# A change to a kernel

A Trainium2 kernel in raw Bass. Each change is traced through the code before it is run; then its result is given, and at the end why.

## The inputs

From the reference program:

~~~python
D_MODEL = 1024
BATCH = 1
SEQ = 1024
DEPTH = 1
D_MIX = D_MODEL
D_SGU = D_MIX // 2
SGU_GROUPS = 4
SGU_GROUP_DIM = D_SGU // SGU_GROUPS
CHUNK = 128
N_HEADS = 8
HEAD_DIM = (D_MIX - D_SGU) // N_HEADS
N_KV_HEADS = 2
GQA_GROUP = N_HEADS // N_KV_HEADS
ROT_DIM = HEAD_DIM // 4
ROPE_THETA = 500000.0
IDX_HEADS = 8
IDX_DIM = 64
TOPK_MAX = 256
Q_BLOCK = 128
D_FF = 4 * D_MODEL
EPS = 1e-6
COL_SIZES = (D_SGU, D_SGU,
             N_HEADS * HEAD_DIM,
             N_KV_HEADS * HEAD_DIM,
             N_KV_HEADS * HEAD_DIM,
             IDX_HEADS * IDX_DIM,
             IDX_DIM,
             IDX_HEADS)
D_IN = sum(COL_SIZES)
_first_inputs = first_inputs
_narrow_inputs = first_inputs
RWKV_WIDTH = D_MODEL // 2
RWKV_HEAD = 64
RWKV_HEADS = RWKV_WIDTH // RWKV_HEAD
DECAY_LORA = 64
AAA_LORA = 64
GATE_LORA = 128
LNX_EPS = 64e-5
DECAY_SCALE = math.exp(-0.5)
SSM_WIDTH = D_MODEL // 2
SSM_GROUP = 16
SSM_GROUPS = SSM_WIDTH // SSM_GROUP
SSM_STATE = 64
def setup_inputs(seed=0):
    out = dict(first_inputs(seed))
    for name, value in second_inputs(seed + 1).items():
        if name != "x":
            out[name + "_2"] = value
    return out
def setup_inputs(seed=0):
    import zlib
    import numpy as np
    out = dict(_drawn_inputs(seed))
    spreads = {}
    factors = {}
    for name, (base, spread) in spreads.items():
        noise = np.random.default_rng([zlib.crc32(name.encode()), seed]).standard_normal(out[name].shape)
        drawn = base * np.exp(spread * noise) if base else spread * noise
        out[name] = __import__('jax').numpy.asarray(drawn.astype(out[name].dtype))
    for name, factor in factors.items():
        out[name] = (out[name] * factor).astype(out[name].dtype)
    return out
~~~

## The kernel

This version passes the check below. Parts that the changes do not touch are left out, as marked.

~~~python
from contextlib import ExitStack, nullcontext
import numpy as np
import concourse.bass as bass
from concourse import mybir
P = 128
S = 1024
D = 1024
HALF = 512
KT = D // P
NT = S // P
D_SGU = 512
HEADS = 8
HD = 64
# ... lines 14 to 19 left out
SHIFT_TILES = 14
GATE_TILES = 16
SSM_TILES = 16
# ... lines 23 to 37 left out
COLS = [
# ... lines 39 to 44 left out
COL_AT = {}
# ... lines 46 to 61 left out
        self.sem = nc.alloc_semaphore(name) if ctx is None else ctx.enter_context(nc.semaphore(name))
# ... lines 63 to 66 left out
    def __init__(self, of, base, every=1):
        self.sem, self.of, self.base, self.every = of.sem, of, base, every
    def at(self, count):
        return self.of.n + self.base + self.every * count
class Core:
    def __init__(self, nc, ctx, dram):
        self.nc, self.ctx, self.dram = nc, ctx, dram
        self.names, self.shared, self.passing = {}, {}, None
        self.ring_order, self.ring_turn = [], 0
        self.psum = ctx.enter_context(nc.psum_tensor("psum", [P, 8, HALF], F32))
        self.ring = self.sbuf(ctx, "weight_ring", [P, RING, KT * P])
        self.cols = self.sbuf(ctx, "cols", [P, N_COLS])
# ... lines 79 to 89 left out
        self.acc_free = self.flag("acc_free")
        self.posted = self.flag("posted")
# ... lines 92 to 101 left out
        self.pe_done = self.flag("pe_done")
        self.load_done = self.flag("load_done")
# ... lines 104 to 114 left out
    def pair(self, ctx, name, shape):
# ... lines 116 to 133 left out
        at = COL_AT[name][0] + t
        return self.cols[:, at:at + n]
    def const(self, name):
        at, n = CONST_AT[name]
        return self.consts[:, at:at + n]
class Chain:
    def __init__(self, eng, of):
        self.eng, self.of, self.n = eng, of, of.n
# ... lines 142 to 151 left out
    sem, value = chain
# ... lines 153 to 161 left out
def prefetch(sp, K, after, used0, total):
    if after is None:
        return
    weights, cols = after
# ... lines 166 to 169 left out
def rms_norm(nc, K, ctx, src, tiles, out, gain, bias=None, add=None, size=None, eps="eps",
             side=None, store=None):
    size = size or tiles * P
    with ExitStack() as ctx:
        sq = K.sbuf(ctx, "squares", [P, 2, S])
        odd = K.sbuf(ctx, "odd_squares", [P, S])
# ... lines 176 to 180 left out
        with nc.Block(no_gpsimd_drain=True) as block:
            if side or store is not None:
                @block.sync
                def _(sp):
                    if side:
                        sp.dma_start(side[0], side[1]).then_inc(K.load_done.sem, 16)
# ... lines 187 to 277 left out
def opening(nc, K, x, of, cos, sin, room, w_val):
    LATER = 2 * KT
    FIRST_BY_PE, ALTERNATE = KT + 1, 3
    psum = K.psum
    with ExitStack() as ctx:
# ... lines 283 to 285 left out
        part, row, sq = room[:, 0, :], room[0:1, 1, :], room[:, 2:4, :]
# ... lines 287 to 297 left out
        _, after = K.turn_of_ring()
        by_pe = [s for s in range(FIRST_BY_PE, LATER) if (s - FIRST_BY_PE) % 2 == 0 or s > FIRST_BY_PE + 2 * (ALTERNATE - 1)]
        by_dve = [s for s in range(LATER) if s not in by_pe]
        at = {}
# ... lines 302 to 308 left out
        with nc.Block(no_gpsimd_drain=True) as block:
            @block.sync
            def _(sp):
                sp.dma_start(K.cols[:], K.dram["cols"]).then_inc(K.setup.sem, 16)
                sp.dma_start(K.consts[:], K.dram["consts"]).then_inc(K.setup.sem, 16)
                sp.dma_start(pos_i[:], K.dram["positions"].broadcast_to([P, S])).then_inc(K.load_done.sem, 16)
# ... lines 315 to 317 left out
                for s in range(LATER):
                    if s >= RING:
                        wait_emptied(sp, s - RING)
                    sp.dma_start(K.ring[:, s % RING, :], K.dram["w_ada"][s]).then_inc(K.slab_loaded[s % RING].sem, 16)
                sp.dma_start(w_val, K.dram["w_val"]).then_inc(w_val_landed.sem, 16)
                weights, cols = after
                for slot in range(RING):
                    wait_emptied(sp, LATER - RING + slot)
                    sp.dma_start(K.ring[:, slot, 0:cols], weights[slot]).then_inc(K.slab_loaded[slot].sem, 16)
            @block.tensor
            def _(pe):
                def add_to_row(standing, moving, first, last):
                    for h in range(2):
                        mm = pe.matmul(psum[0:1, 2 + h, :], standing, moving[:, h * HALF:(h + 1) * HALF], start=first,
                                       stop=last)
                        if last:
                            mm.then_inc(K.pe_done.sem, 1)
# ... lines 335 to 355 left out
                mm.then_inc(K.pe_done.sem, 1)
# ... lines 357 to 365 left out
                mm.then_inc(K.pe_done.sem, 1)
                K.stay_busy(pe, 0, 14)
            @block.vector
            def _(dve):
# ... lines 370 to 390 left out
                dve.tensor_copy(rows_again.rearrange("p (a i) -> p a i", i=16),
                                K.const("ident")[0:16, 0:16].unsqueeze(1).broadcast_to([16, 8, 16])).then_inc(rows_ready, 1)
# ... lines 393 to 407 left out
                dve.wait_ge(K.pe_done.sem, pe0 + 1)
                c.step(dve.tensor_tensor(out=K.mod[:, 0:KT], in0=psum[:, 6, 0:KT], in1=K.col("b_ada", 0, KT), op=ALU.add))
                dve.wait_ge(K.pe_done.sem, pe0 + 4)
# ... lines 411 to 419 left out
            def _(act):
# ... lines 421 to 423 left out
                act.sem_inc(K.acc_free.sem, 2)
                act.sem_inc(K.posted.sem, 2)
# ... lines 426 to 443 left out
                for h in range(2):
                    act.wait_ge(K.pe_done.sem, pe0 + 2 + h)
                    act.activation(row[:, h * HALF:(h + 1) * HALF], psum[0:1, 2 + h, :], ACT.Copy).then_inc(row_kept.sem, 1)
# ... lines 447 to 456 left out
SIGNED = 2
# ... lines 458 to 466 left out
TURN = 16
# ... lines 468 to 473 left out
def rotate_and_score(nc, K, x, parts, rot, cos, sin, packed, partner, score, val, w_idx, w_val, bits):
    N = 10
    weights = [K.dram["w_rot"][t] for t in ROT_ORDER]
    high, low = parts
    psum = K.psum
    used0, loaded0 = K.slab_used.n + RING, [f.n for f in K.slab_loaded]
    ahead, after = K.turn_of_ring()
# ... lines 481 to 485 left out
    with ExitStack() as ctx:
# ... lines 487 to 514 left out
        with nc.Block(no_gpsimd_drain=True) as block:
            @block.sync
            def _(sp):
# ... lines 518 to 520 left out
                def load_mod(q):
                    if q < FIRST_BY_RING:
                        if q >= 4:
                            sp.wait_ge(mod_added.sem, mod_added.n + q - 3)
                        sp.dma_start(slots[q % 4], K.dram["w_ada"][2 * KT + q]).then_inc(landed[q % 4].sem, 16)
# ... lines 526 to 531 left out
                    sp.dma_start(K.ring[:, slot, :], K.dram["w_ada"][2 * KT + q]).then_inc(K.slab_loaded[slot].sem, 16)
# ... lines 533 to 547 left out
            def _(pe):
                def score_pair(p):
# ... lines 550 to 553 left out
                    for i in (2 * p, 2 * p + 1):
                        b, h = steps[i]
                        rows, n = slice((h % 2) * HD, (h % 2 + 1) * HD), (b + 1) * P
# ... lines 557 to 571 left out
                for t in range(N):
                    pe.wait_ge(K.slab_split.sem, split0 + t + 1)
                    if t >= 2:
                        pe.wait_ge(K.acc_free.sem, kept0 + t - 1)
# ... lines 576 to 591 left out
            def _(act):
# ... lines 593 to 609 left out
                for t in range(N):
# ... lines 611 to 616 left out
                    act.activation(rot[:, t, :], two(2 * (t % 2)), ACT.Copy).then_inc(K.acc_free.sem, 1)
# ... lines 618 to 620 left out
            def _(pool):
                def pack(t):
                    at = 2 * TURN * GROUPS[group_of[t]].index(t)
                    pool.wait_ge(K.acc_free.sem, kept0 + t + 1)
# ... lines 625 to 656 left out
            def _(dve):
# ... lines 658 to 661 left out
                def rotate(g):
                    tiles = GROUPS[g]
                    rows, other = slice(0, 2 * TURN * len(tiles)), partner
                    dve.wait_ge(rows_packed, 32 * (tiles[-1] + 1))
                    dve.stream_shuffle(other[rows], packed[rows, :], PARTNER).then_inc(swapped, 1)
                    dve.wait_ge(swapped, g + 1)
                    dve.tensor_tensor(out=packed[rows, :], in0=packed[rows, :], in1=cos[rows, :], op=ALU.mult).then_inc(times_cos, 1)
                    dve.tensor_tensor(out=other[rows], in0=other[rows], in1=sin[rows, :], op=ALU.mult).then_inc(times_sin, 1)
                    dve.wait_ge(times_cos, g + 1)
                    dve.wait_ge(times_sin, g + 1)
                    dve.tensor_tensor(out=packed[rows, :], in0=packed[rows, :], in1=other[rows], op=ALU.subtract).then_inc(rotated, 1)
# ... lines 673 to 742 left out
def select_and_gate(nc, K, parts, merged, score, bits, rot, found, cos, sin, packed):
# ... lines 744 to 752 left out
    ahead, after = K.turn_of_ring()
    assert ahead
    with ExitStack() as ctx:
# ... lines 756 to 767 left out
        most, side, grow = (K.sbuf(ctx, n, [P, SIGNED]) for n in ("most_less", "side", "to_next"))
# ... lines 769 to 791 left out
        with nc.Block(no_gpsimd_drain=True) as block:
            @block.sync
            def _(sp):
                sp.dma_start(w[:], K.dram["w_spatial"]).then_inc(K.load_done.sem, 16)
                sp.dma_start(bias[:], K.dram["b_spatial"].broadcast_to([P, 4, P])).then_inc(K.load_done.sem, 16)
# ... lines 797 to 815 left out
            def _(pe):
                def tokens(n, k, first, last):
                    slot, cols, at = k // 2, slice(k % 2 * D_SGU, (k % 2 + 1) * D_SGU), slice(n * P, (n + 1) * P)
# ... lines 819 to 834 left out
                def sum_mod():
# ... lines 836 to 839 left out
                    mm.then_inc(K.pe_done.sem, 1)
# ... lines 841 to 897 left out
            def _(act):
                def gelu_gate(t):
                    act.wait_ge(K.slab_used.sem, used0 + RING + RING + t + 1)
                    act.wait_ge(K.pe_done.sem, pe0 + 1)
# ... lines 902 to 953 left out
            def _(pool):
# ... lines 955 to 988 left out
                def rotate_last(part):
                    rows, other = packed[turned_rows, :], partner[turned_rows, :]
# ... lines 991 to 1032 left out
            def _(dve):
# ... lines 1034 to 1075 left out
                def add_mod_bias():
                    dve.wait_ge(K.pe_done.sem, pe0 + 1)
# ... lines 1078 to 1151 left out
def attend(nc, K, rot, val, never, found, out, gated):
# ... lines 1153 to 1170 left out
    with ExitStack() as ctx:
# ... lines 1172 to 1189 left out
        psum = K.psum
# ... lines 1191 to 1228 left out
        with nc.Block(no_gpsimd_drain=True) as block:
# ... lines 1230 to 1254 left out
            def _(pe):
                def logits(p):
                    pair = (2 * p, 2 * p + 1)
                    b = steps[2 * p][0]
                    n = (b + 1) * P
                    for lo in range(0, n, HALF):
                        w = min(HALF, n - lo)
                        for i in pair:
# ... lines 1263 to 1265 left out
                            rows = slice((u % 2) * HD, (u % 2 + 1) * HD)
# ... lines 1267 to 1468 left out
def mix_and_ffn(nc, K, x_twin, room_twin, hid_twin, weights, x_from, w_up, w_down, gain, bias, first, x_dram, kept, out=None, shared_block=None):
# ... lines 1470 to 1472 left out
    ahead, after = K.turn_of_ring()
# ... lines 1474 to 1476 left out
    psum = K.psum
# ... lines 1478 to 1481 left out
    def tiles(buf, i, n=1):
# ... lines 1483 to 1518 left out
    with ExitStack() as ctx:
# ... lines 1520 to 1647 left out
        with nc.Block(no_gpsimd_drain=True) if shared_block is None else nullcontext(shared_block) as block:
            @block.sync
            def _(sp):
# ... lines 1651 to 1778 left out
                for n in range(STEPS):
# ... lines 1780 to 1785 left out
                    if 50 <= n < 50 + RING and after is not None:
                        slab, cols = n - 50, after[1]
                        sp.dma_start(K.ring[:, slab, 0:cols], after[0][slab]).then_inc(K.slab_loaded[slab].sem, 16)
# ... lines 1789 to 1810 left out
            def _(pe):
# ... lines 1812 to 1893 left out
                def up(what, i):
                    side, slot, of, bank = {
# ... lines 1896 to 2751 left out
def shift_and_features(nc, K, h, parts, parts_dram, decay_dram, gate_dram, mag, s5_dram, w_ahead, block):
    dram = K.dram
    high, low = parts
    gate, bonus = h[:, 0:WT, :], h[:, WT:2 * WT, :]
    N = SHIFT_TILES + GATE_TILES
    psum = K.psum
    used0, loaded0 = K.slab_used.n + RING, [f.n for f in K.slab_loaded]
    high0, split0, tile0 = K.slab_high.n - 2, K.slab_split.n - 2, K.tile_split.n - 2 * KT
    free0, mixed0, load0 = K.acc_free.n + 2, K.posted.n + 2, K.load_done.n
    pe_sem, act_sem, dve_sem = K.pe_done.sem, K.act_done.sem, K.dve_done.sem
    pe0, act0, dve0 = K.pe_done.n, K.act_done.n, K.dve_done.n
    ahead, after = K.turn_of_ring()
    assert ahead
    PE_EVENTS = [("gate", j, g) for j in range(WT) for g in range(2)]
    ACT_EVENTS = ["gate_in", "decay_in"] + [("gate", j, g) for j in range(WT) for g in range(2)]
    DVE_EVENTS = ["one_less"]
    for j in range(WT):
        PE_EVENTS += [("rates", j, 0)] + ([("bonus", j - 1)] if j else []) + [("rates", j, 1), ("sums", j)]
# ... lines 2770 to 2778 left out
    PE_EVENTS.append(("bonus", WT - 1))
    ACT_EVENTS += ["dt", "sin", "cos", "half", "exp_small"]
    pe_at, act_at, dve_at = ({e: base + n + 1 for n, e in enumerate(events)}
                             for base, events in ((pe0, PE_EVENTS), (act0, ACT_EVENTS), (dve0, DVE_EVENTS)))
    EARLY, LATE = 6 * 16, 3 * 16
    with ExitStack() as ctx:
        def buf(name, shape):
            return K.sbuf(ctx, name, list(shape))
        w_high = K.sbuf(ctx, "weight_high", [P, 2, KT * P], F32R)
        w_low = K.sbuf(ctx, "weight_low", [P, 2, KT * P], F32R)
        zm = buf("z_mixed", (P, 7, S))
        up = buf("lora_up", (P, 2, W2))
        no_reset = buf("no_reset", (P, HALF))
        one_less = buf("one_less_mu", (P, SHIFT_TILES))
        end = buf("decay_end", (P, WT, S // CH))
        feature = buf("features", (P, 10, 2, HALF))
        kk, norm, k_mod, b, run, tmp, rate, a, e0, e1 = (feature[:, n] for n in range(10))
        M, B = SSM_TILES, BLOCK
        dt, are, small, em, theta, turns, cos, sin, half, t0, t1, nr, ar, ai, rden, cr, ci = (
# ... lines 2798 to 2805 stand in the diff
        flat = feature[:].rearrange("p a g f -> p (a g f)")
        win = flat[:, 0:2 * M * B * 16].rearrange("p (o s m c) -> p o s m c", o=2, s=M, m=B)
        table = flat[:, 0:2 * M * P].rearrange("p (o s f) -> p o s f", o=2, s=M)
        q = flat[:, 2 * M * P:2 * M * P + 2 * M * PW * 16].rearrange("p (o s m c) -> p o s m c", o=2, s=M, m=PW)
        rest = flat[:, 2 * M * P + 2 * M * PW * 16:]
        b1, b2, t16 = (rest[:, n * M * 16:(n + 1) * M * 16].rearrange("p (s c) -> p s c", s=M) for n in range(3))
        pw = rest[:, 3 * M * 16:3 * M * 16 + 2 * M * PW].rearrange("p (o s n) -> p o s n", o=2, s=M)
        power = rest[:, 3 * M * 16 + 2 * M * PW:3 * M * 16 + 2 * M * PW + 20 * M].rearrange("p (o m s) -> p o m s", o=2, m=10)
        spare = zm[:, 2:7, :].rearrange("p t s -> p (t s)")
        product = spare[:, 0:M * PW * 16].rearrange("p (s m c) -> p s m c", s=M, m=PW)
        turned_stage = spare[:, 3 * S:5 * S].rearrange("p (n f) -> p n f", n=4)
# ... lines 2817 to 2822 stand in the diff
        LOADS = 2 * 4 + 8
        def wide(x, n):
            return x.unsqueeze(2).broadcast_to([P, M, n])
        early = [K.shared_flag(f"landed_{g}") for g in range(2)]
# ... lines 2827 to 2830 left out
        def of_heads(odd):
            return slice(odd * HD, (odd + 1) * HD)
        def sums_of(g, odd):
            return psum[of_heads(odd ^ g), 6 + odd, :]
# ... lines 2835 to 2839 left out
        def at(g):
            return slice(g * HALF, (g + 1) * HALF)
# ... lines 2842 to 2850 left out
        def wait_mixed(eng, n):
            eng.wait_ge(K.posted.sem, mixed0 + n + 1)
# ... lines 2853 to 2855 left out
        with nullcontext():
            @block.vector
            def _(dve):
# ... lines 2859 to 2867 left out
                def mix(n):
                    t, to = SHIFT_ORDER[n], zm[:, room_of(n), 1:S]
                    dve.wait_ge(K.acc_free.sem, free0 + n + 1)
                    dve.scalar_tensor_tensor(out=to, in0=banks(n).rearrange("p b f -> p (b f)")[:, 0:S - 1],
                                             scalar=K.col("mu", t), in1=to, op0=ALU.mult, op1=ALU.add) \
                        .then_inc(K.posted.sem, 1)
# ... lines 2874 to 2886 left out
                    done(("before", j, g), dve.tensor_tensor(out=tmp[:, g, :], in0=run[:, g, :], in1=rate[:, g, :],
                                                             op=ALU.subtract))
                def guard(j, g):
                    dve.wait_ge(pe_sem, pe_at["sums", j])
# ... lines 2891 to 2988 left out
                def inputs_scaled():
                    dve.wait_ge(K.load_done.sem, s5_load0 + 16 * LOADS)
# ... lines 2991 to 2994 left out
                def spread(x, n):
                    return x[:].unsqueeze(2).broadcast_to([P, M, n, 16])
                def powers(o, n):
                    return pw[:, o, :, 0:n].unsqueeze(3).broadcast_to([P, M, n, 16])
                def inputs_to_state(o):
# ... lines 3000 to 3004 left out
                    c.step(dve.tensor_tensor(out=win[:, o], in0=spread(x, B), in1=powers(0, B), op=ALU.mult))
                    c(dve.tensor_tensor(out=product[:, :, 0:B], in0=spread(y, B), in1=powers(1, B), op=ALU.mult))
                    c(dve.tensor_tensor(out=win[:, o], in0=win[:, o], in1=product[:, :, 0:B], op=op))
                    made["win", o] = c.n
                def state_to_outputs(o):
                    if o == 0:
                        c(dve.tensor_scalar(c_im[:], c_im[:], -1.0, None, op0=ALU.mult))
                    x, y, op = ((c_re, c_im, ALU.add), (c_im, c_re, ALU.subtract))[o]
                    c.step(dve.tensor_tensor(out=q[:, o], in0=spread(x, PW), in1=powers(0, PW), op=ALU.mult))
                    c(dve.tensor_tensor(out=product, in0=spread(y, PW), in1=powers(1, PW), op=ALU.mult))
# ... lines 3015 to 3025 stand in the diff
                    c(dve.tensor_copy(power[:, 1, 0, :], sin[:]))
                    for m in range(1, 10):
                        pc, ps = power[:, 0, m - 1, :], power[:, 1, m - 1, :]
# ... lines 3029 to 3033 left out
                def first_phases():
                    dve.wait_ge(win_turned.sem, win_turned.n + 2)
                    c(dve.memset(table[:, 0, :, 0:1], 1.0))
                    c(dve.memset(table[:, 1, :, 0:1], 0.0))
                def more_phases(m, parts_of=(0, 1)):
# ... lines 3039 to 3041 left out
                    part = product.rearrange("p s m c -> p (s m c)")[:, 0:M * n].rearrange("p (s n) -> p s n", n=n)
                    for o in parts_of:
                        x, y, op = ((er, ei, ALU.subtract), (ei, er, ALU.add))[o]
                        c(dve.tensor_tensor(out=table[:, o, :, n:2 * n], in0=x, in1=pc, op=ALU.mult))
                        c(dve.tensor_tensor(out=part, in0=y, in1=ps, op=ALU.mult))
# ... lines 3047 to 3056 stand in the diff
                for n in range(N):
                    if n + 2 < N:
                        split_w(n + 2)
# ... lines 3060 to 3063 left out
                    if n < SHIFT_TILES:
# ... lines 3065 to 3089 left out
                    if n in (23, 24):
                        state_to_outputs(n - 23)
                    if n == 25:
                        first_phases()
# ... lines 3094 to 3104 stand in the diff
            def _(sp):
                def load(n):
                    sp.wait_ge(K.slab_split.sem, split0 + n - RING + 1)
                    sp.dma_start(K.ring[:, n % RING, :],
                                 dram["w_shift"][SHIFT_ORDER[n]] if n < SHIFT_TILES else dram["w_gates"][n - SHIFT_TILES]) \
# ... lines 3110 to 3142 left out
                def load_state_space():
                    sp.wait_ge(act_sem, act_at["a", WT - 1, 1])
                    for to, name in ((b_re, "b_re"), (b_im, "b_im"), (c_re, "c_re"), (c_im, "c_im")):
                        for g in range(2):
                            rows = slice(g * HD, (g + 1) * HD)
                            sp.dma_start(to[rows], dram[name][rows, :, g * 16:(g + 1) * 16]).then_inc(K.load_done.sem, 16)
                    d_at = COL_AT["d_skip"][0]
# ... lines 3150 to 3156 stand in the diff
                    for half in range(2):
                        sp.dma_start(decay_dram[:, 2 * j + half, :], end[half * HD:(half + 1) * HD, j, :]) \
                            .then_inc(decay_stored.sem, 16)
                sp.dma_start(up[:], dram["lora_up"]).then_inc(K.load_done.sem, 16)
                sp.dma_start(no_reset[:], dram["r_consts"][:, R_AT["no_reset"][0]:R_AT["no_reset"][0] + HALF]) \
# ... lines 3162 to 3164 left out
                for n in range(N):
# ... lines 3166 to 3177 left out
                    if n >= SHIFT_TILES:
                        t = n - SHIFT_TILES
                        sp.wait_ge(K.acc_free.sem, free0 + n + 1)
                        sp.dma_start(gate_dram[t], stage(t)).then_inc(gates_stored[t % 2].sem, 16)
                    if n == 15:
                        load_state_space()
                    if n in (22, 23):
                        sp.wait_ge(stage_copied.sem, stage_copied.n + 4 * (n - 21))
                        sp.dma_start(win_dram[:, n - 22], turned_stage).then_inc(stage_stored.sem, 16)
# ... lines 3187 to 3200 stand in the diff
                    sp.wait_ge(late[g].sem, late0[g] + LATE * WT)
                    sp.wait_ge(gates_stored[g].sem, gates0[g] + 16 * (GATE_TILES // 2 - 1))
                sp.wait_ge(decay_stored.sem, decay_stored.n + 32 * WT)
            @block.tensor
            def _(pe):
                c = Chain(pe, K.pe_done)
                def product(n, inside=None):
                    pe.wait_ge(K.slab_split.sem, split0 + n + 1)
                    if n < SHIFT_TILES + 2:
                        wait_mixed(pe, n - 2)
                    else:
                        pe.wait_ge(K.acc_free.sem, free0 + n - 1)
                    for k in range(KT):
                        if k == KT // 2 and inside:
                            inside()
                        cols = slice(k * P, (k + 1) * P)
                        for m, (w, x) in enumerate(((w_high, high), (w_high, low), (w_low, high))):
                            for g in range(2):
                                mm = pe.matmul(banks(n)[:, g, :], w[:, n % 2, cols], x[:, k, at(g)],
                                               start=(k == 0 and m == 0), stop=(k == KT - 1 and m == 2))
                    mm.then_inc(K.slab_used.sem, 1)
                def part_of_half(n, g, k):
                    cols = slice(k * P, (k + 1) * P)
                    whi, wlo = w_ahead[n]
                    for m, (w, x) in enumerate(((whi, high), (whi, low), (wlo, high))):
                        mm = pe.matmul(banks(n)[:, g, :], w[:, cols], x[:, k, at(g)],
# ... lines 3227 to 3243 left out
                def rates(j, g):
                    cols = slice(j * P, (j + 1) * P)
                    if j or g:
                        pe.wait_ge(act_sem, act_at["a", j - (g == 0), 1 - g])
                    pe.matmul(psum[:, 4, :], up[0:64, 0, cols], zm[0:64, 0, at(g)], start=True, stop=True)
                    c.step(pe.matmul(psum[:, 5, :], up[64:128, 0, cols], zm[64:128, 0, at(g)], start=True, stop=True))
                def sums_by_quadrant(of):
                    for g in range(2):
                        for odd in range(2):
                            rows = of_heads(odd)
                            mm = pe.matmul(sums_of(g, odd), K.const("head_ones")[rows, rows], of[rows, g, :], start=True, stop=True)
# ... lines 3255 to 3263 left out
                def turn_win(o):
                    pe.wait_ge(dve_sem, made["win", o])
                    if o:
                        pe.wait_ge(stage_copied.sem, stage_copied.n + 4)
                    for s in range(M):
# ... lines 3269 to 3282 stand in the diff
                    column = (n - 4) // 3
                    if n >= 2:
# ... lines 3285 to 3292 stand in the diff
                    if n in (2, 3):
                        for j in (2 * n - 4, 2 * n - 3):
                            for g in range(2):
# ... lines 3296 to 3307 left out
            def _(act):
# ... lines 3309 to 3311 left out
                def keep(n):
                    wait_used(act, n)
                    if n < SHIFT_TILES:
# ... lines 3315 to 3320 left out
                        act.activation(zm[:, room_of(n), :], banks(n), ACT.Identity, scale=one_less[:, t:t + 1]) \
                            .then_inc(K.acc_free.sem, 1)
                    else:
                        t = n - SHIFT_TILES
# ... lines 3325 to 3330 left out
                        act.activation(stage(t), banks(n), ACT.Sigmoid).then_inc(K.acc_free.sem, 1)
# ... lines 3332 to 3347 left out
                    act.wait_ge(dve_sem, dve_at["before", j, g])
# ... lines 3349 to 3366 left out
                    for name, x in (("sin", sin), ("cos", cos), ("half", half)):
                        done(name, act.activation(x[:], x[:], ACT.Sin))
                    done("exp_small", act.activation(t0[:], small[:], ACT.Exp))
                def copy_stage(turn, ready, rows):
# ... lines 3371 to 3379 stand in the diff
                    if n == 16:
                        done("dt", act.activation(dt[:], K.col("log_dt", 0, M), ACT.Exp))
                        angles()
                    if n == 22:
# ... lines 3384 to 3392 stand in the diff
                    if n == 1:
                        wait_mixed(act, 1)
                        done("decay_in", act.activation(zm[0:64, 0, :], zm[0:64, 0, :], ACT.Tanh))
                    if n in (2, 3):
# ... lines 3397 to 3400 left out
                    if n >= 3 and j < WT:
# ... lines 3402 to 3405 left out
                            square(j, 0)
                            square(j, 1)
                            exps(j, 0)
                        if i == 2:
# ... lines 3410 to 3417 stand in the diff
        f.n += many
    for n in range(N):
        K.slab_loaded[n % RING].n += 16
def split_proj(dve, K, n, w_parts):
# ... lines 3422 to 3426 left out
def rwkv_chunks(nc, K, parts_dram, con, decay, y, bonus, gate, room, more_room, u_tokens, u_dram, block, w_parts):
    H, LEVELS = HEADS, 4
    TURNS = 4
    with ExitStack() as ctx:
        def buf(name, shape):
            return K.sbuf(ctx, name, list(shape))
# ... lines 3433 to 3455 left out
        low = buf("a_low", (P, H, CH))
# ... lines 3457 to 3474 left out
        psum = K.psum
# ... lines 3476 to 3487 left out
        def bank_heads(bank, n=HD):
# ... lines 3489 to 3496 left out
        def wait_u2(eng):
            eng.wait_ge(K.pe_done.sem, K.pe_done.n)
            eng.wait_ge(table_stored.sem, table_stored.n)
            eng.wait_ge(K.load_done.sem, K.load_done.n)
        with nullcontext():
            @block.sync
            def _(sp):
# ... lines 3504 to 3506 left out
                sp.wait_ge(K.pe_done.sem, K.pe_done.n)
# ... lines 3508 to 3518 left out
            def _(pe):
                def pair(n, rows, first, j, c):
# ... lines 3521 to 3525 left out
                def scores(n, jj):
# ... lines 3527 to 3542 left out
                    for jp in range(2):
                        j = 2 * jj + jp
                        for c in range(2):
                            for odd in range(2):
                                cols = slice(jp * 256 + c * P, jp * 256 + (c + 1) * P)
# ... lines 3548 to 3707 left out
                def variance(n):
                    pe.wait_ge(squared, n + 1)
                    pe.wait_ge(upper_x_made, min(n + 2, NT))
                    pe.matmul(psum[:, 3, :], K.const("head_ones"), sq[:], start=True, stop=True).then_inc(var_ready, 1)
# ... lines 3712 to 3875 left out
            def _(dve):
                wait_u2(dve)
                dve.memset(z[:, 0], 0.0).then_inc(z_made, 1)
                dve.scalar_tensor_tensor(out=centre[:], in0=K.const("head_ones"), scalar=-1.0 / HD,
                                         in1=K.const("ident"), op0=ALU.mult, op1=ALU.add).then_inc(centre_made, 1)
                def mask_scores(n, jj):
                    dve.wait_ge(abde_ready, 2 * n + jj + 1)
                    for odd in range(2):
                        bank = ((6, 7), (4, 5))[jj][odd]
                        dve.tensor_tensor(
# ... lines 3886 to 3889 left out
                            .broadcast_to([P, 2, 2, P]), op=ALU.mult).then_inc(abde_masked, 1)
# ... lines 3891 to 4024 left out
            def _(pool):
                ident = K.const("ident")
# ... lines 4027 to 4030 left out
                def eyes(n):
                    if n >= 2:
                        pool.wait_ge(x2_ready, 2 * (n - 1))
                    pool.tensor_copy(T[:, n % 2], eye[:].unsqueeze(1).broadcast_to([P, H, CH])).then_inc(eye_made, 1)
# ... lines 4035 to 4069 left out
BLOCK = 8
PW = BLOCK + 1
N_MASKS = (N_R - S) // P
def u2_tokens(nc, K, parts, room, con, decay, decay_dram, block):
    high, low = parts
    used0, loaded0 = K.slab_used.n, [f.n for f in K.slab_loaded]
    ahead, after = K.turn_of_ring()
    assert ahead and WT == RING
    with ExitStack() as ctx:
# ... lines 4079 to 4088 left out
        with nullcontext():
            @block.sync
            def _(sp):
# ... lines 4092 to 4095 left out
                for half, rows in enumerate((slice(0, HD), slice(HD, P))):
# ... lines 4097 to 4100 left out
                    sp.dma_start(decay[rows], chunk_decay[half]).then_inc(K.load_done.sem, 16)
# ... lines 4102 to 4122 left out
            def _(pe):
                for i, k in enumerate(reversed(range(KT))):
                    pe.wait_ge(K.slab_split.sem, split0 + i + 1)
                    at = slice(k * P, (k + 1) * P)
                    for m in range(BLOCK):
                        j = BLOCK - 1 - m
                        if i == 0 and m in (0, 2):
                            pe.wait_ge(K.acc_free.sem, K.acc_free.n + 1 + m // 2)
# ... lines 4131 to 4133 left out
                        if i == KT - 1:
                            mm.then_inc(K.pe_done.sem, 1)
# ... lines 4136 to 4138 left out
            def _(act):
                for m in range(BLOCK):
                    act.wait_ge(K.pe_done.sem, ready0 + m + 1)
# ... lines 4142 to 4153 left out
def rwkv_output(nc, K, out, y, parts, w_parts, g_a, gate_dram, s5, s5_dram, u_dram, last_tile, block):
    N, B = KT, BLOCK
    _, table, q, win_t, toeplitz = s5
    win_dram, table_dram, q_dram, lag_dram = s5_dram
    weights = K.dram["w_rwkv_proj"]
    psum = K.psum
# ... lines 4160 to 4162 left out
    ahead, after = K.turn_of_ring()
    assert ahead
    LOADS, BY_ACT = 2 + 2 * B, 2
    late_rounded = K.shared_flag("y_tiles_rounded_by_dve")
    squared, normed, var_copied = (last_tile[n] for n in ("squared", "normed", "var_copied"))
    with nullcontext():
# ... lines 4169 to 4189 left out
        with nullcontext():
            @block.sync
            def _(sp):
# ... lines 4193 to 4211 left out
                sp.wait_ge(K.load_done.sem, load0 + 16 * LOADS)
# ... lines 4213 to 4218 left out
            def _(pe):
# ... lines 4220 to 4239 left out
                for n in range(2, N):
                    pe.wait_ge(K.slab_split.sem, split0 + n + 1)
                    pe.wait_ge(K.acc_free.sem, free0 + n - 1)
# ... lines 4243 to 4248 left out
            def _(act):
# ... lines 4250 to 4259 left out
                for n in range(N):
                    wait_used(act, n)
                    act.activation(out[:, n, :], banks(n).rearrange("p b f -> p (b f)"), ACT.Copy) \
                        .then_inc(K.acc_free.sem, 1)
            @block.vector
            def _(dve):
# ... lines 4266 to 4286 left out
                for n in range(N):
# ... lines 4288 to 4290 left out
                    dve.wait_ge(K.acc_free.sem, free0 + n + 1)
                    dve.tensor_tensor(out=out[:, n, :], in0=out[:, n, :], in1=g_a[:, n, :], op=ALU.mult) \
                        .then_inc(K.posted.sem, 1)
# ... lines 4294 to 4299 left out
def ssm_blocks(nc, K, s5, u, y, block):
    mag, table, q, win_t, toeplitz = s5
    N, B, QUADS = SSM_TILES, BLOCK, SSM_TILES // 4
    psum = K.psum
    with ExitStack() as ctx:
# ... lines 4305 to 4313 left out
        at, last_four = {}, {"outputs_ready": out_ready, "y_made": y_made}
# ... lines 4315 to 4317 left out
        with nullcontext():
# ... lines 4319 to 4359 left out
            def _(pe):
# ... lines 4361 to 4369 left out
                def state_inputs(four):
# ... lines 4371 to 4373 left out
                    for o in range(2):
                        bank = 2 * (four % 2) + o
                        for i in range(4):
                            s = 4 * four + i
                            for g in range(2):
                                rows = slice(g * HD, (g + 1) * HD)
# ... lines 4380 to 4391 left out
                def add_states(four):
                    if four == 0:
                        pe.wait_ge(q_landed.sem, q_landed.n + 16)
                    for o in range(2):
                        pe.wait_ge(K.dve_done.sem, at["states", four, o])
                        for g in range(2):
                            rows = slice(g * HD, (g + 1) * HD)
# ... lines 4399 to 4416 left out
                pe.wait_ge(K.acc_free.sem, K.acc_free.n + 2)
# ... lines 4418 to 4462 left out
def combine(nc, K, ya, yb, ys, gate, gate_dram, last_four, block):
    N, ACCS, width = 2 * KT, 3, WT * P
# ... lines 4465 to 4470 left out
    psum = K.psum
    weights = [K.dram["w_glu"][n // 2 + KT * (n % 2)] for n in range(N)]
    ahead, after = K.turn_of_ring()
# ... lines 4474 to 4478 left out
    with ExitStack() as ctx:
# ... lines 4480 to 4488 left out
        with nullcontext():
# ... lines 4490 to 4502 left out
            def _(pe):
# ... lines 4504 to 4506 left out
                def slab(n):
                    if n >= ACCS:
                        pe.wait_ge(K.acc_free.sem, accfree0 + n - ACCS + 1)
# ... lines 4510 to 4530 left out
                def last_slab():
                    pe.wait_ge(K.acc_free.sem, accfree0 + LAST - ACCS + 1)
# ... lines 4533 to 4544 left out
            def _(act):
# ... lines 4546 to 4552 left out
                for n in range(LAST):
                    t = n // 2
                    act.wait_ge(K.slab_used.sem, used0 + RING + n + 1)
                    if n % 2 == 0:
                        act.activation(halves(yb[:, t, :]), acc(n), ACT.Identity, bias=bias(t, 0)).then_inc(K.acc_free.sem, 1)
                    else:
                        if t >= 2:
                            act.wait_ge(K.posted.sem, post0 + t - 1)
                        act.activation(halves(stage[:, t % 2, :]), acc(n), ACT.Sigmoid, bias=bias(t, 1)) \
                            .then_inc(K.acc_free.sem, 1)
                act.wait_ge(K.posted.sem, post0 + KT - 2)
# ... lines 4564 to 4566 left out
                act.activation(stage[:, 1, HALF:S], acc(LAST)[:, 1, :], ACT.Sigmoid, bias=bias(KT - 1, 1)) \
                    .then_inc(K.acc_free.sem, 1)
            @block.vector
            def _(dve):
# ... lines 4571 to 4576 left out
                def gate_value(t):
                    dve.wait_ge(landed[t // 2].sem, landed0[t // 2] + 16)
                    dve.wait_ge(K.acc_free.sem, accfree0 + 2 * t + 1)
# ... lines 4580 to 4592 left out
                for n in range(LAST):
# ... lines 4594 to 4597 left out
                    else:
                        dve.wait_ge(K.acc_free.sem, accfree0 + n + 1)
                        mix(n // 2, slice(0, S), n // 2 + 1).then_inc(K.posted.sem, 1)
                dve.wait_ge(half_passed, 1)
                mix(KT - 1, slice(0, HALF), KT)
                dve.wait_ge(K.acc_free.sem, accfree0 + N)
                mix(KT - 1, slice(HALF, S), KT + 1).then_inc(K.posted.sem, 1)
# ... lines 4605 to 4609 left out
def build(nc, dram):
    with ExitStack() as ctx:
        K = Core(nc, ctx, dram)
        full, narrow = KT * P, WT * P
        K.ring_order = [
            (dram["w_ada"], full), ([dram["w_rot"][t] for t in ROT_ORDER], full), (dram["w_v"], full),
            (dram["w_out"], full), ([dram["w_shift"][t] for t in SHIFT_ORDER], full), (dram["w_u2"], full),
            (dram["w_rwkv_proj"], narrow), ([dram["w_glu"][n // 2 + KT * (n % 2)] for n in range(2 * KT)], narrow),
            (dram["w_out2"], full),
        ]
        K.passing = []
# ... lines 4621 to 4646 left out
        with ExitStack() as mid:
# ... lines 4648 to 4655 left out
            s5_dram = [nc.dram_tensor(name, shape, F32).ap() for name, shape in (
# ... lines 4657 to 4665 left out
        with ExitStack() as sm:
            y = K.sbuf(sm, "y", [P, WT, S])
            with ExitStack() as rw:
                M = SSM_TILES
# ... lines 4670 to 4711 left out
        at, n = CONST_AT[name]
# ... lines 4713 to 4725 left out
def lay_out(x):
# ... lines 4727 to 4746 left out
    cols = np.concatenate([columns(vec[name]) for name, _ in COLS], axis=1)
# ... lines 4748 to 4764 left out
    same = r // CH == c // CH
    def put(name, m, i=0):
        at = R_AT[name][0] + i * m.shape[1]
# ... lines 4768 to 4798 left out
def kernel(**inputs):
# ... lines 4800 to 4803 left out
    dram = {k[3:]: nc.dram_tensor(k, a.shape, mybir.dt.from_np(a.dtype), kind="ExternalInput").ap()
            for k, a in arrays.items()}
    name, shape = _OUT
    dram["out"] = nc.dram_tensor(name, shape, F32, kind="ExternalOutput").ap()
# ... lines 4808 to 4810 left out
~~~

## The check

Each version is built for the chip and then run in the instruction-level simulator with its race detector on. The run must end, and the outputs must be finite and agree with the reference within bounds. A version can fail by a data race, a semaphore race, a deadlock, NaN or inf, wrong values, a read of memory that it has not written, or a refusal by the build. The simulator fills memory that was never written with NaN and refuses most reads of bytes that still belong to an earlier tile.

## Change 1, to the kernel above

~~~diff
--- before.py
+++ after.py
@@ -2798,8 +2798,8 @@
             buf(n, (P, M)) for n in (
                 "dt", "are", "dt_are", "expm1", "theta", "theta_turns", "cos_theta", "sin_theta", "sin_half", "s5_t0",
                 "s5_t1", "nr", "abar_re", "abar_im", "rden", "coef_re", "coef_im"))
-        skip = buf("skip_by_group", (16, 2, 4, 4))
-        skip_at = no_reset[0:16].rearrange("p (g s c) -> p g s c", g=2, s=M)
+        skip = buf("skip_by_group", (HD + 16, 4, 4))
+        skip_at = no_reset[:, 0:M * 16].rearrange("p (s c) -> p s c", s=M)
         b_re, b_im, c_re, c_im = (up[:].rearrange("p o f -> p (o f)")[:, n * M * 16:(n + 1) * M * 16]
                                   .rearrange("p (s c) -> p s c", s=M) for n in range(4))
         a_im = K.col("a_im", 0, M)
@@ -2817,6 +2817,9 @@
         win_turned, lag_made, stage_copied, skip_added, stage_stored, made_stored = (K.shared_flag(n) for n in (
             "s5_turned", "s5_lag_made", "s5_copied", "s5_skip_added", "s5_stage_stored", "s5_stored"))
         table_stored = K.shared_flag("s5_table_stored")
+        def lag_rows(g, s):
+            at = ((g + s) % 2) * HD
+            return slice(at, at + 16)
         s5_load0 = K.load_done.n + 32
         win_dram, table_dram, q_dram, lag_dram = s5_dram
         made = {}
@@ -3015,11 +3018,12 @@
                     c(dve.tensor_tensor(out=q[:, o], in0=q[:, o], in1=product, op=op))
                     made["q"] = c.n
                 def skip_diagonal():
-                    for g in range(2):
+                    for side in range(2):
+                        rows = lag_rows(side, 0)
                         c(dve.tensor_tensor(
-                            out=skip_at[:, g].rearrange("p (t f) c -> p t f c", f=4),
-                            in0=K.const("ident")[0:16, 0:16].unsqueeze(1).unsqueeze(1).broadcast_to([16, 4, 4, 16]),
-                            in1=skip[:, g].rearrange("p f t -> p t f").unsqueeze(3).broadcast_to([16, 4, 4, 16]),
+                            out=skip_at[rows].rearrange("p (t f) c -> p t f c", f=4),
+                            in0=K.const("ident")[rows, rows].unsqueeze(1).unsqueeze(1).broadcast_to([16, 4, 4, 16]),
+                            in1=skip[rows].rearrange("p f t -> p t f").unsqueeze(3).broadcast_to([16, 4, 4, 16]),
                             op=ALU.mult))
                 def phase_powers():
                     c(dve.tensor_copy(power[:, 0, 0, :], cos[:]))
@@ -3047,10 +3051,12 @@
                         c(dve.tensor_tensor(out=table[:, o, :, n:2 * n], in0=table[:, o, :, n:2 * n],
                                             in1=part, op=op))
                     made["table"] = c.n
-                def add_skip(g):
-                    dve.wait_ge(stage_copied.sem, stage_copied.n + 8 + 4 * (g + 1))
-                    first = turned_stage[0:16].rearrange("p n (s f) -> p (n s) f", f=P)[:, :, 0:16]
-                    dve.tensor_tensor(out=first, in0=first, in1=skip_at[:, g], op=ALU.add).then_inc(skip_added.sem, 1)
+                def add_skip():
+                    dve.wait_ge(stage_copied.sem, stage_copied.n + 16)
+                    for side in range(2):
+                        rows = lag_rows(side, 0)
+                        first = turned_stage[rows].rearrange("p n (s f) -> p (n s) f", f=P)[:, :, 0:16]
+                        dve.tensor_tensor(out=first, in0=first, in1=skip_at[rows], op=ALU.add).then_inc(skip_added.sem, 1)
                 done("one_less", dve.tensor_scalar(one_less[:], K.col("mu", 0, SHIFT_TILES), -1.0, 1.0, op0=ALU.mult,
                                                    op1=ALU.add))
                 dve.wait_ge(K.load_done.sem, load0 + 32)
@@ -3094,11 +3100,10 @@
                         for m in range(4):
                             more_phases(m)
                     if n == 26:
-                        add_skip(0)
+                        add_skip()
                         more_phases(4)
                         more_phases(5)
                     if n == 27:
-                        add_skip(1)
                         more_phases(6)
                 K.dve_done.n = c.n
             @block.sync
@@ -3150,7 +3155,7 @@
                     for four in range(4):
                         for g in range(2):
                             row = 32 * four + 16 * g
-                            sp.dma_start(skip[:, g, four, :], dram["cols"][row:row + 16, d_at:d_at + 4]) \
+                            sp.dma_start(skip[lag_rows(g, four), four, :], dram["cols"][row:row + 16, d_at:d_at + 4]) \
                                 .then_inc(K.load_done.sem, 16)
                 def store_decay(j):
                     sp.wait_ge(act_sem, act_at["end", j, 1])
@@ -3187,14 +3192,17 @@
                     if n == 25:
                         sp.wait_ge(dve_sem, made["q"])
                         sp.dma_start(q_dram, q).then_inc(made_stored.sem, 16)
-                    if n in (26, 27):
-                        g = n - 26
-                        sp.wait_ge(skip_added.sem, skip_added.n + g + 1)
-                        sp.dma_start(lag_dram[:, g], turned_stage[0:16]).then_inc(stage_stored.sem, 16)
+                    if n == 26:
+                        sp.wait_ge(skip_added.sem, skip_added.n + 2)
+                        for g in range(2):
+                            for odd in range(2):
+                                of, to = (at.rearrange("p n (s q f) -> p q (n s) f", q=2, f=P)[:, odd]
+                                          for at in (turned_stage[lag_rows(g, odd)], lag_dram[:, g]))
+                                sp.dma_start(to, of).then_inc(stage_stored.sem, 16)
                     if n == N - 1:
                         sp.wait_ge(dve_sem, made["table"])
                         sp.dma_start(table_dram, table).then_inc(table_stored.sem, 16)
-                sp.wait_ge(stage_stored.sem, stage_stored.n + 64)
+                sp.wait_ge(stage_stored.sem, stage_stored.n + 96)
                 sp.wait_ge(made_stored.sem, made_stored.n + 16)
                 for g in range(2):
                     sp.wait_ge(early[g].sem, early0[g] + EARLY * WT)
@@ -3269,14 +3277,17 @@
                         mm = pe.transpose(psum[:, 4 + s // 4, (s % 4) * P:(s % 4 + 1) * P],
                                           win[:, o, s].rearrange("p m c -> p (m c)"), K.const("ident"))
                     mm.then_inc(win_turned.sem, 1)
-                def lags(g):
+                def lags():
                     pe.wait_ge(dve_sem, made["q"])
-                    pe.wait_ge(stage_copied.sem, stage_copied.n + 8 + 4 * g)
-                    rows = slice(g * HD, (g + 1) * HD)
-                    for s in range(M):
+                    pe.wait_ge(stage_copied.sem, stage_copied.n + 8)
+                    for pair in range(0, M, 2):
                         for o, x in enumerate((b1, b2)):
-                            mm = pe.matmul(psum[0:16, 4 + s // 4, (s % 4) * P:(s % 4 + 1) * P], x[rows, s, :],
-                                           q[rows, o, s, 0:B, :].rearrange("p m c -> p (m c)"), start=(o == 0), stop=(o == 1))
+                            for s in (pair, pair + 1):
+                                for g in range(2):
+                                    rows = of_heads(g)
+                                    mm = pe.matmul(psum[lag_rows(g, s), 4 + s // 4, (s % 4) * P:(s % 4 + 1) * P], x[rows, s, :],
+                                                   q[rows, o, s, 0:B, :].rearrange("p m c -> p (m c)"),
+                                                   start=(o == 0), stop=(o == 1))
                     mm.then_inc(lag_made.sem, 1)
                 first_two()
                 for n in range(N):
@@ -3285,8 +3296,8 @@
                         product(n, (lambda: bonus_sums(column - 1)) if n >= 7 and (n - 4) % 3 == 0 and column <= WT else None)
                     if n in (22, 23):
                         turn_win(n - 22)
-                    if n in (25, 26):
-                        lags(n - 25)
+                    if n == 25:
+                        lags()
                     if n == 2:
                         pe.wait_ge(K.load_done.sem, load0 + 32)
                         pe.wait_ge(act_sem, act_at["decay_in"])
@@ -3371,9 +3382,10 @@
                     act.wait_ge(ready[0].sem, ready[0].n + ready[1])
                     if turn:
                         act.wait_ge(stage_stored.sem, stage_stored.n + 16 * turn)
-                    for four in range(4):
-                        act.activation(turned_stage[rows, four, :], psum[rows, 4 + four, :], ACT.Copy) \
-                            .then_inc(stage_copied.sem, 1)
+                    for at in rows:
+                        for four in range(4):
+                            act.activation(turned_stage[at, four, :], psum[at, 4 + four, :], ACT.Copy) \
+                                .then_inc(stage_copied.sem, 1)
                 act.wait_ge(dve_sem, dve_at["one_less"])
                 for n in range(N):
                     keep(n)
@@ -3384,9 +3396,9 @@
                         for g in range(2):
                             act.wait_ge(early[g].sem, early0[g] + EARLY * WT)
                     if n in (22, 23):
-                        copy_stage(n - 22, (win_turned, n - 21), slice(0, P))
-                    if n in (25, 26):
-                        copy_stage(n - 23, (lag_made, n - 24), slice(0, 16))
+                        copy_stage(n - 22, (win_turned, n - 21), (slice(0, P),))
+                    if n == 25:
+                        copy_stage(2, (lag_made, 1), (lag_rows(0, 0), lag_rows(1, 0)))
                     if n == 0:
                         wait_mixed(act, 0)
                         done("gate_in", act.activation(zm[:, 4, :], zm[:, 4, :], ACT.Sigmoid))
@@ -3410,8 +3422,8 @@
                             invert(j)
                             exps(j, 1)
     for f, many in ((K.slab_used, N), (K.slab_high, N - 2), (K.slab_split, N - 2),
-                    (K.acc_free, N), (K.posted, SHIFT_TILES), (K.load_done, 32 + 16 * LOADS), (win_turned, 2), (lag_made, 2), (stage_copied, 16),
-                    (skip_added, 2), (stage_stored, 64), (made_stored, 16), (K.pe_done, len(PE_EVENTS)),
+                    (K.acc_free, N), (K.posted, SHIFT_TILES), (K.load_done, 32 + 16 * LOADS), (win_turned, 2), (lag_made, 1), (stage_copied, 16),
+                    (skip_added, 2), (stage_stored, 96), (made_stored, 16), (K.pe_done, len(PE_EVENTS)),
                     (K.act_done, len(ACT_EVENTS)), (decay_stored, 32 * WT),
                     (early[0], EARLY * WT), (early[1], EARLY * WT), (late[0], LATE * WT), (late[1], LATE * WT),
                     (gates_stored[0], 8 * GATE_TILES), (gates_stored[1], 8 * GATE_TILES)):
~~~

### Trace

1. The diff, hunk by hunk.
- `skip` becomes `(HD + 16, 4, 4)`. `skip_at` becomes a view of all partitions of `no_reset`, columns 0:256.
- New `lag_rows(g, s)`: partitions 0:16 when g+s is even, 64:80 when it is odd.
- `skip_diagonal` loops over the two row sets.
- `add_skip` runs once, waits for `stage_copied` +16, and posts `skip_added` twice.
- The DVE loop calls `add_skip` at n=26 only.
- The skip DMAs land in `skip[lag_rows(g, four), four, :]`.
- SP stores the lags at n=26 in four DMAs; the `stage_stored` total goes from 64 to 96.
- `lags` runs once on PE. It writes PSUM banks 4 to 7 at rows `lag_rows(g, s)`, with loop order pair, o, s, g, and posts `lag_made` once.
- PE calls `lags()` at n=25 only.
- `copy_stage` takes a tuple of row sets, and ACT calls it at n=25 with two of them.
- Closing counts: `lag_made` 1, `stage_stored` 96.

2. Is every byte of `skip` that gets read also written? Row set 0:16 receives (g=0, four=0), (g=1, four=1), (g=0, four=2), (g=1, four=3). Row set 64:80 receives the other four pairs. That is eight DMAs, matching `LOADS = 2 * 4 + 8`, and all four f entries of both sets are filled. Partitions 16:64 of `skip` stay unwritten, but `skip[rows]` with rows 0:16 or 64:80 never reads them.

3. Does `skip_diagonal` build the right diagonal? The output index is s = 4t + f, so s and f have the same parity and f selects the same g as `lag_rows(g, s)` does. `ident[64:80, 64:80]` is a diagonal block. Both inputs and the output start at the same partition, which avoids the quadrant hang. `no_reset` has 512 columns and 256 are used. The call site of `skip_diagonal` is left out, so its order after the last scan use of `no_reset` cannot be read. It is a DVE write of columns already overwritten before, now on more partitions.

4. Semaphore counts of the stage. Turns 0 and 1 each copy `(slice(0, P),)`, four increments each, so `stage_copied` reaches 8. `lags` waits for `stage_copied.n + 8`, so banks 4 to 7 have been evacuated. Turn 2 has two row sets of four copies, giving 16. `add_skip` waits for +16, and the closing table says 16. `stage_stored` is 16 + 16 from the two win stores and 4 × 16 from the lags, which is 96. Turn 2 of `copy_stage` waits for +32, which both win stores supply. `lag_made` gets one increment and `(lag_made, 1)` waits for one. `skip_added` gets two increments and SP waits for +2. All agree.

5. Can the merged schedule lock up? PE at n=25 waits on `made["q"]`, which DVE posts at n=24 through `state_to_outputs(1)`. ACT at n=25 waits for `lag_made`, DVE at n=26 waits for ACT, and SP at n=26 waits for DVE. The chain runs DVE 24, PE 25, ACT 25, DVE 26, SP 26. In the printed lines nothing earlier waits on SP's n=26 store. No cycle shows.

6. Do the store patterns match? `p n (s q f) -> p q (n s) f` with f=128, q=2 splits 512 as s=2, q=2. A block's index is 4n + 2s + q, so q is its parity. `[:, odd]` leaves p, 8, 128, and the merged (n s) steps are uniform because 2 × 256 = 512. The source rows are `lag_rows(g, odd)` and the destination is `lag_dram[:, g]`. The four DMAs cover each g and each parity once. Partition is dim 0 on the SBUF side. This is sound.

7. The stage copies. ACT reads `psum[at, 4 + four, :]` for rows 0:16 and 64:80. For s = 0 to 15, each bank's four 128-column blocks are written at both row sets, since g=0 and g=1 fall on opposite sets. Every element copied has been written.

8. The accumulation groups in `lags`, run by hand. For pair = 0, bank 4:
- o=0, s=0, g=0: partitions 0:16, columns 0:128, start=True.
- o=0, s=0, g=1: partitions 64:80, columns 0:128, start=True.
- o=0, s=1, g=0: partitions 64:80, columns 128:256, start=True.
- o=0, s=1, g=1: partitions 0:16, columns 128:256, start=True.
- o=1, s=0, g=0: partitions 0:16, columns 0:128, start=False.
- The other three follow with start=False.

Does the fourth disturb the first? The Trainium skill's PSUM page states that a `first_mm` matmul clears the written bits of the whole 2 KiB bank over the 32-partition quadrants it writes. The fourth matmul writes quadrant 0 of bank 4, so it clears the bits of columns 0:128 there. It then sets only the bits of columns 128:256. The fifth matmul finds clear bits on columns 0:128 and overwrites. The product of `b1` with `q[:, 0]` for s=0, g=0 is lost.

9. The same in quadrant 2: the third matmul (s=1, g=0) clears the bits of the second (s=0, g=1), so the o=1 matmul of s=0, g=1 overwrites as well. For s=1 nothing starts between its o=0 and o=1, so both its sums are right. A middle pair, 6, has s=6 and 7, both in bank 5, with the same pattern. The last pair, 14, has s=14 and 15 in bank 7. Every pair lies inside one bank because s//4 is equal for s and s+1. All eight even s lose their o=0 term, for both g. The previous code ran s outside o, closing each group before the next start, so it had no such overlap.

10. Does the loss reach the output? The halved lag blocks are copied to `turned_stage`, receive the skip diagonal, and are stored in `lag_dram`, whose buffer is handed on through `s5_dram`. The o=0 term is a full half of the complex product, not a rounding term. The values stay finite.

11. A second matter: `x[rows, s, :]` with rows 0:64 and 64:128 uses two row tiles. Matmuls 1 and 4 write one bank × quadrant from different row tiles, as do 2 and 3. The skill's PSUM page says such writes raise a collision or give wrong sums when they overlap. `sums_of` in the same function keeps each bank to one row tile, while `lags` does not. Whether the race detector treats two writes of the one PE queue as unordered is not shown by the code, so this fault is possible and not certain under the check.

12. Weighing. The cleared written bits are certain on every schedule, since they follow from PE program order alone. The row-tile conflict would be reported earlier if it is checked, but that is less sure. Counts, store patterns and skip placement all hold. The forecast is finite but wrong values, from the even s blocks of the lag matrices.

Verdict before the run: it gives wrong values (chance of passing: 5 in 100).

### Result

The version failed with a data race.

~~~text
PsumBankConflict: PSUM bank conflict (core 0): PE WRITE(psum) and the earlier PE WRITE(psum) both use PSUM bank 4, partitions 64-95, and nothing orders them: the earlier instruction is PE instruction #6026 and engine PE is only synchronized with PE instructions through #5976. PSUM collision: two Tensor Engine matmuls from different row tiles (stationary operands at SBUF partitions 64 and 0, tiling mode 64x32) write the same PSUM bank quadrant (partitions 64-79 and 64-79) without ordering. The PE array runs different row tiles of one tiling mode concurrently; on trn2 this is NRT error 1004 (PSUM_COLLISION) at 4 or more fp32 columns per matmul and silently wrong sums at 1-2 columns.
Prior Instruction I-14664 :  PE Matmult out=[dt.float32@psum_set+264192:[[4096, 16], [1, 128]]] in=[dt.float32@features_set+659456:[[10240, 64], [1, 128]], dt.float32@features_set+664064:[[10240, 64], [1, 16]]] start_tensor_calc=True stop_tensor_calc=False tile_size=(64, 32) tile_position=(64, 64) 
Current Instruction I-14665 :  PE Matmult out=[dt.float32@psum_set+264320:[[4096, 16], [1, 128]]] in=[dt.float32@features_set+4240:[[10240, 64], [1, 128]], dt.float32@features_set+8720:[[10240, 64], [1, 16]]] start_tensor_calc=True stop_tensor_calc=False tile_size=(64, 32) tile_position=(0, 64) 
~~~

## Trying a fix

Step 11 found it: I-14664 is its second matmul (row tile 64), I-14665 its third (row tile 0), both in bank 4, partitions 64-79. This repair gives each bank quadrant one row tile in `lag_rows`, and closes each `s` before the next start, against the loss of steps 8 and 9.

~~~diff
--- before.py
+++ after.py
@@ -2819,5 +2819,5 @@
         table_stored = K.shared_flag("s5_table_stored")
         def lag_rows(g, s):
-            at = ((g + s) % 2) * HD
+            at = g * HD
             return slice(at, at + 16)
         s5_load0 = K.load_done.n + 32
@@ -3281,12 +3281,11 @@
                     pe.wait_ge(dve_sem, made["q"])
                     pe.wait_ge(stage_copied.sem, stage_copied.n + 8)
-                    for pair in range(0, M, 2):
+                    for s in range(M):
                         for o, x in enumerate((b1, b2)):
-                            for s in (pair, pair + 1):
-                                for g in range(2):
-                                    rows = of_heads(g)
-                                    mm = pe.matmul(psum[lag_rows(g, s), 4 + s // 4, (s % 4) * P:(s % 4 + 1) * P], x[rows, s, :],
-                                                   q[rows, o, s, 0:B, :].rearrange("p m c -> p (m c)"),
-                                                   start=(o == 0), stop=(o == 1))
+                            for g in range(2):
+                                rows = of_heads(g)
+                                mm = pe.matmul(psum[lag_rows(g, s), 4 + s // 4, (s % 4) * P:(s % 4 + 1) * P], x[rows, s, :],
+                                               q[rows, o, s, 0:B, :].rearrange("p m c -> p (m c)"),
+                                               start=(o == 0), stop=(o == 1))
                     mm.then_inc(lag_made.sem, 1)
                 first_two()
~~~

Row tile 0 now writes only quadrant 0 and row tile 64 only quadrant 2, and each `s` ends its two-term sum before the next start clears bits there. Skip loads, diagonal, copies and stores all follow `lag_rows`, and no count changes. The failing run passed the first two matmuls, which share bank 4 across different quadrants, so that pairing looks accepted. What remains is a fault in left-out lines, such as the `no_reset` writes on partitions 64 to 79. Chance of passing: 86 in 100.

The patched version passed the check.

The run confirms that one row tile per bank quadrant, with each `s` closed before the next, passes; it was not run on a chip. This cures the fault and keeps the merged pass. It gives up the parity swap: two of the four pairings of `g` and output rows remain, and the `s` of `lag_rows` is unused. The loop-order hunk was not tested alone.

## Why change 1 failed

The deciding rule is in the message and on the Trainium skill's PSUM page: different row tiles of one tiling mode may not write one bank quadrant without ordering, disjoint columns do not help, and queue order is not enough. The earlier `lags(g)` used one row tile per pass, and its g=1 pass waited on the copies of the g=0 result. A chip is harmed by the failing version: at 128 columns the page gives error 1004. The patched loop still writes one bank from two row tiles, in different quadrants. The check accepts that and the page's measured collision is within one quadrant, but the vendor guide quoted there bars different row tiles from one bank at the same time.

The trace in hindsight. Step 11 named the fault and the very matmuls, then left it open: "Whether the race detector treats two writes of the one PE queue as unordered is not shown by the code". Step 12 called it "less sure" than the accumulation fault. The PSUM page measures such writes as a collision, and the conflict arises at the third instruction of the loop, before any bad sum could be compared. That should have put it first. The forecast of finite but wrong values in step 12, and with it the verdict, did not come true: the run stopped at the conflict.

Steps 8 and 9 hold by the page's `first_mm` rule: the o=0 term of every even s would be overwritten. No run showed this by itself, since the failing version stopped at the conflict. The patched version does not have it, because both terms of one s are issued before the next s starts in the same bank quadrant.

To carry over. When a loop over partition halves is merged so that matmuls with stationary operands at different start partitions alternate, list bank, output quadrant and row tile for consecutive matmuls: two row tiles of one tiling mode that write one bank quadrant can collide when only queue order stands between them, even with disjoint columns.
